# A change to a kernel

A Trainium2 kernel in Tile. Each change is traced through the code before it is run; then its result is given, and at the end why.

## The inputs

From the reference program:

~~~python
D_MODEL = 1024
BATCH = 1
SEQ = 256
DEPTH = 2
GRID_W = 64
CTX_LEN = 256
D_FF = 2816
N_SUB = 3
N_MOD = 3 * N_SUB
FFN_HALF = 0.5
NORM_EPS = 1e-6
ROPE_THETA = 10000.0
DEEP_ALPHA = (2 * DEPTH) ** 0.25
DEEP_BETA = (8 * DEPTH) ** -0.25
A_HEADS = 8
A_KV = 2
A_HD = 64
WINDOW = 128
BLOCK = 128
B_HEADS = 4
B_DK = 128
B_DV = 128
CONV_K = 5
CHUNK = 64
C_HEADS = 8
C_KV = 2
C_HD = 128
Q_BLOCK = 128
N_EVEN = (DEPTH + 1) // 2
N_ODD = DEPTH // 2
A_Q = A_HEADS * A_HD
A_KVW = A_KV * A_HD
B_QK = B_HEADS * B_DK
B_VW = B_HEADS * B_DV
B_QKV = 2 * B_QK + B_VW
AB_SIZES = (A_Q, A_KVW, A_KVW, B_QKV, B_VW, B_HEADS, B_HEADS, B_HEADS, B_HEADS)
AB_IN = A_Q + 2 * A_KVW + B_QKV + B_VW + 4 * B_HEADS
AB_OUT = A_Q + B_VW
C_IN = C_HEADS * C_HD + 2 * C_KV * C_HD
C_OUT = C_HEADS * C_HD
kernel_name = 'hybrid_dit_window_delta_axial_gqa'
_drawn_inputs = setup_inputs
def setup_inputs(seed: int = 0) -> dict:
    key = jax.random.key(seed)
    ks = jax.random.split(key, 24)
    f32 = jnp.float32
    nrm = lambda k, shape, sc: jax.random.normal(k, shape, f32) * sc
    dt = jnp.exp(jax.random.uniform(ks[13], (N_EVEN, 2, B_HEADS), f32, np.log(1e-3), np.log(1e-1)))
    return {
        'x': nrm(ks[0], (BATCH, SEQ, D_MODEL), 1.0),
        'c': nrm(ks[1], (BATCH, D_MODEL), 1.0),
        'ctx': nrm(ks[2], (BATCH, CTX_LEN, D_MODEL), 1.0),
        'c_ctx': nrm(ks[3], (D_MODEL,), 1.0),
        'ada_w': nrm(ks[4], (DEPTH, D_MODEL, N_MOD * D_MODEL), 0.5 * D_MODEL ** -0.5),
        'ada_b': nrm(ks[5], (DEPTH, N_MOD * D_MODEL), 0.02),
        'ln_g': 1.0 + nrm(ks[6], (DEPTH, N_SUB, D_MODEL), 0.02),
        'ln_b': nrm(ks[7], (DEPTH, N_SUB, D_MODEL), 0.02),
        'ffn_w_gu': nrm(ks[8], (DEPTH, 2, D_MODEL, 2 * D_FF), D_MODEL ** -0.5),
        'ffn_w_down': nrm(ks[9], (DEPTH, 2, D_FF, D_MODEL), DEEP_BETA * D_FF ** -0.5),
        'ab_w_in': nrm(ks[10], (N_EVEN, D_MODEL, AB_IN), D_MODEL ** -0.5),
        'ab_conv_w': nrm(ks[11], (N_EVEN, CONV_K, B_QKV), CONV_K ** -0.5),
        'ab_a_log': jnp.log(jax.random.uniform(ks[12], (N_EVEN, 2, B_HEADS), f32, 1.0, 16.0)),
        'ab_dt_bias': dt + jnp.log(-jnp.expm1(-dt)),
        'ab_gnorm': 1.0 + nrm(ks[14], (N_EVEN, B_DV), 0.02),
        'ab_sink': nrm(ks[15], (N_EVEN, A_HEADS), 0.5),
        'ab_w_out': nrm(ks[16], (N_EVEN, AB_OUT, D_MODEL), DEEP_BETA * AB_OUT ** -0.5),
        'c_w_in': nrm(ks[17], (N_ODD, D_MODEL, C_IN), D_MODEL ** -0.5),
        'c_q_norm': 1.0 + nrm(ks[18], (N_ODD, C_HD), 0.02),
        'c_k_norm': 1.0 + nrm(ks[19], (N_ODD, C_HD), 0.02),
        'c_w_out': nrm(ks[20], (N_ODD, C_OUT, D_MODEL), DEEP_BETA * C_OUT ** -0.5),
    }
def setup_inputs(seed=0):
    import zlib
    import numpy as np
    out = dict(_drawn_inputs(seed))
    spreads = {}
    factors = {'ctx': 5.439,
     'c_ctx': 2.86,
     'ada_b': 7.157,
     'ab_a_log': 7.827,
     'ab_dt_bias': 4.274,
     'ab_gnorm': 29.69,
     'ab_sink': 64.0,
     'c_q_norm': 25.892,
     'c_k_norm': 24.262}
    for name, (base, spread) in spreads.items():
        noise = np.random.default_rng([zlib.crc32(name.encode()), seed]).standard_normal(out[name].shape)
        drawn = base * np.exp(spread * noise) if base else spread * noise
        out[name] = __import__('jax').numpy.asarray(drawn.astype(out[name].dtype))
    for name, factor in factors.items():
        out[name] = (out[name] * factor).astype(out[name].dtype)
    return out
~~~

## The kernel

This version passes the check below. Parts that the changes do not touch are left out, as marked.

~~~python
from contextlib import ExitStack, contextmanager
import numpy as np
import concourse.bass as bass
import concourse.tile as tile
from concourse import mybir
from concourse._compat import with_exitstack
from concourse.masks import make_identity
F32 = mybir.dt.float32
F32R = mybir.dt.float32r
AF = mybir.ActivationFunctionType
ALU = mybir.AluOpType
AX = mybir.AxisListType
PSUM = bass.MemoryType.PSUM
DRAM = bass.MemoryType.DRAM
D = 1024
KD = 8
TOK = 512
LAT = 256
DFF = 2816
NFF = 22
HFF = 11
EPS = 1e-6
ALPHA = 4.0 ** 0.25
WR_BUFS = 2
CORE, EXT = 2, 4
LAT_TAGS = ("gu", "gu", "gu", "x")
class Backbone:
    def __init__(self, ctx, tc, io):
        self.ctx, self.tc, self.nc, self.io = ctx, tc, tc.nc, io
        pool = lambda name, bufs=1, **kw: ctx.enter_context(tc.tile_pool(name=name, bufs=bufs, **kw))
        self.pool = pool
        self.const = pool("const")
        self.res = pool("res")
        self.wts = pool("wts", reuse_waits="tile")
        self.dram = pool("dram", space=DRAM)
        self.chain, self.pending, self.ctx_tag, self.lnpool = None, None, "dn", None
        self.lat_tags = LAT_TAGS
    def new_ht(self):
        self.hi = self.res.tile([128, KD, TOK], F32R, tag="hthi", name="ht_hi")
        self.lo = self.res.tile([128, KD, TOK], F32R, tag="htlo", name="ht_lo")
    def phase_pool(self, name):
        return self.tc.tile_pool(name=name, bufs=1, reuse_waits="tile")
    @contextmanager
    def psum(self, **bufs):
        with self.tc.tile_pool(name="ps", bufs=1, space=PSUM, reuse_waits="tile") as self.ps:
            self.ps_bufs = bufs
            yield
    def bank(self, tag, name=None):
        return self.ps.tile([128, 512], F32, tag=tag, name=name or tag, bufs=self.ps_bufs[tag])
    def setup(self):
        nc, c, io = self.nc, self.const, self.io
        self.ident = c.tile([128, 128], F32, name="ident")
        make_identity(nc, self.ident)
        self.mhalf = c.tile([128, 16], F32, name="mhalf")
        nc.gpsimd.memset(self.mhalf, -0.5)
        self.phalf = c.tile([128, 16], F32, name="phalf")
        nc.gpsimd.memset(self.phalf, 0.5)
        self.st = c.tile([128, KD, 32], F32, name="st")
        nc.gpsimd.memset(self.st, 0.0)
        self.cols = c.tile([128, 18, KD, 2], F32, name="cols")
        self.lncol = c.tile([128, 2, 6, KD], F32, name="lncol")
        self.r = self.res.tile([128, 4, D], F32, tag="r", name="r")
        self.new_ht()
        self.gsc = self.dram.tile([6, 2, D], F32, name="gsc")
        cc = c.tile([16, 128], F32, name="cc")
# ... lines 66 to 68 left out
        pt = self.bank("x")
# ... lines 70 to 73 left out
        lg = c.tile([96, 128], F32, name="lg")
        nc.scalar.dma_start(out=lg[0:48], in_=io["ln_g"].rearrange("a b (k p) -> (a b k) p", p=128))
        nc.scalar.dma_start(out=lg[48:96], in_=io["ln_b"].rearrange("a b (k p) -> (a b k) p", p=128))
        pt = self.bank("x")
        nc.tensor.transpose(out=pt[:, 0:96], in_=lg, identity=self.ident[:96, :96])
        nc.vector.tensor_copy(out=self.lncol.rearrange("p a b k -> p (a b k)"), in_=pt[:, 0:96])
    def ada_steps(self, u, startup=False):
        nc, io = self.nc, self.io
# ... lines 82 to 84 left out
        def begin():
            br = self.adp.tile([128, 512], F32, tag="br", name="br", bufs=1)
            nc.gpsimd.memset(br, 0.0)
            for g in range(4):
                l, s = ls[g // 2]
                o = s * D + (g % 2) * 512
                nc.gpsimd.dma_start(
                    out=br[32 * g:32 * g + 2, :], in_=io["ada_b"][l, o:o + 512].partition_broadcast(2)
                )
            state["br"] = br
            state["pt"] = self.bank("x", "pada")
        def step(k):
            if k == 0:
                begin()
            if startup and k >= 2 and k < 6:
                wa = self.wts.tile([128, 2048], F32, tag="wr", name="wa", bufs=WR_BUFS)
            else:
                wa = self.adp.tile([128, 2048], F32, tag="wa", name="wa", bufs=2)
# ... lines 103 to 120 left out
        def end():
            rows = self.adp.tile([128, 512], F32, tag="rows", name="rows", bufs=1)
            nc.vector.tensor_tensor(out=rows, in0=state["pt"], in1=state["br"], op=ALU.add)
# ... lines 124 to 143 left out
    def load_gate(self, sub, lat_only=False):
        nc = self.nc
        self.gate = self.row.tile([128, 2, D], F32, tag="gate", name="gate", bufs=1)
        for j in range(1 if lat_only else 2):
            nc.gpsimd.dma_start(
                out=self.gate[:, j, :], in_=self.gsc[sub, j, :].partition_broadcast(128)
            )
    def load_ln(self, sub):
        nc, io = self.nc, self.io
        l, s = divmod(sub, 3)
        self.lnr = (self.lnpool or self.row).tile([128, 2, D], F32, tag="gate", name="lnr", bufs=1)
        for i, n in enumerate(("ln_g", "ln_b")):
            d = nc.gpsimd.dma_start(out=self.lnr[:, i, :], in_=io[n][l, s].partition_broadcast(128))
            self.after(d, [self.last_add])
    def mod_cols(self, sub):
# ... lines 159 to 161 left out
        A = self.const.tile([128, KD, 2], F32, tag="mA", name="mA", bufs=2)
        B = self.const.tile([128, KD, 2], F32, tag="mB", name="mB", bufs=2)
# ... lines 164 to 203 left out
    def h32(self):
        if self.lnpool:
            return self.sp.tile([128, 1024], F32, tag="ws", name="h32", bufs=2)[:, 0:LAT]
        return self.row.tile([128, LAT], F32, tag="h32", name="h32", bufs=3)
    def norm_tb(self, tb):
        nc = self.nc
        x = self.r[:, tb, :]
        st = self.const.tile([128, 2, 6], F32, tag="bns", name="bns", bufs=4)
        for h in range(2):
            nc.vector.bn_stats(out=st[:, h, :], in_=x[:, h * 512:(h + 1) * 512])
        mv = self.const.tile([128, 4], F32, tag="mv", name="mv", bufs=4)
# ... lines 215 to 219 left out
        )
    def affine_tb(self, tb, after):
        nc = self.nc
        x = self.r[:, tb, :]
        i = nc.gpsimd.tensor_tensor(out=x, in0=x, in1=self.lnr[:, 0, :], op=ALU.mult)
        self.after(i, [after])
        nc.gpsimd.tensor_tensor(out=x, in0=x, in1=self.lnr[:, 1, :], op=ALU.add)
    def load_w(self, src, eng=None):
        a, b = src.shape[1], src.shape[2]
        t = self.wts.tile([128, 2048], F32, tag="wr", name="wr", bufs=WR_BUFS)
        v = t[:, 0:a * b].rearrange("p (a b) -> p a b", a=a)
        (eng or self.nc.sync).dma_start(out=v, in_=src)
        return v
    def split_w(self, raw, ext=False, eng=None):
        a, b = raw.shape[1], raw.shape[2]
        nc = self.nc
        x, bufs = ("e", EXT) if ext else ("c", CORE)
        pool = self.wts
        if ext not in (True, False):
            pool, x, bufs = ext, "", 2
        hi = pool.tile([128, 1024], F32R, tag="wh" + x, name="wh", bufs=bufs)
        lo = pool.tile([128, 1024], F32R, tag="wl" + x, name="wl", bufs=bufs)
        hv = hi[:, 0:a * b].rearrange("p (a b) -> p a b", a=a)
        lv = lo[:, 0:a * b].rearrange("p (a b) -> p a b", a=a)
        nc.scalar.activation(out=hv, in_=raw, func=AF.Copy)
        (eng or nc.vector).tensor_tensor(out=lv, in0=raw, in1=hv.bitcast(F32), op=ALU.subtract)
        return hv, lv
    def link(self, inst):
        if self.chain is not None:
            if self.chain:
                self.after(inst, self.chain[-1:])
            self.chain.append(inst)
    def mm3(self, out, lhs, rhs, start, stop):
        nc = self.nc
        self.link(nc.tensor.matmul(out=out, lhsT=lhs[0], rhs=rhs[0], start=start, stop=False))
        self.link(nc.tensor.matmul(out=out, lhsT=lhs[0], rhs=rhs[1], start=False, stop=False))
        self.link(nc.tensor.matmul(out=out, lhsT=lhs[1], rhs=rhs[0], start=False, stop=stop))
    def proj(self, pt, hv, lv, rg, m=128):
        t0, t1 = rg
        for k in range(KD):
            self.mm3(
                pt[0:m, t0:t1], (hv[:, k, 0:m], lv[:, k, 0:m]),
                (self.hi[:, k, t0:t1], self.lo[:, k, t0:t1]), k == 0, k == KD - 1,
            )
    def ffn(self, sub, tail, lat_only=False, fill=()):
        nc, io, tc = self.nc, self.io, self.tc
# ... lines 266 to 268 left out
        NT = LAT if lat_only else TOK
        fill = list(fill)
        fp = self.fp
        raws = {}
        def weights(ch):
            p = ch // 2
            if p not in raws:
                raws.clear()
                raws[p] = [self.load_w(wgu[:, :, o + 256 * p:o + 256 * p + 256]) for o in (0, DFF)]
            cc = (ch % 2) * 128
            return [self.split_w(raws[p][q][:, :, cc:cc + 128], ch % 3 > 0) for q in range(2)]
        def evac(c, pts):
            sg = fp.tile([128, NT], F32, tag="sg", name="sg", bufs=2)
            nc.scalar.activation(out=sg, in_=pts[0][:, :NT], func=AF.Silu)
            nc.vector.tensor_tensor(out=sg, in0=sg, in1=pts[1][:, :NT], op=ALU.mult)
            nc.scalar.activation(out=h_hi[:, c, :], in_=sg, func=AF.Copy)
            nc.vector.tensor_tensor(out=h_lo[:, c, :], in0=sg, in1=h_hi[:, c, :].bitcast(F32), op=ALU.subtract)
            for _ in range(2):
                if fill:
                    fill.pop(0)()
        parts = ((0, 6), (6, 14), (14, 22))
        for n, (c0, c1) in enumerate(parts):
            h_hi = fp.tile([128, 8, NT], F32R, tag="hhi", name="hhi")
            h_lo = fp.tile([128, 8, NT], F32R, tag="hlo", name="hlo")
# ... lines 293 to 313 left out
    def down_weights(self, w, k0, k1, dh, plan):
        ws = []
        for a in range(k0, k1, 4):
            raw = self.load_w(w[:, a:min(a + 4, k1), dh * 512:(dh + 1) * 512])
            for b in range(a, min(a + 4, k1), 2):
                hv, lv = self.split_w(raw[:, b - a:b - a + 2, :], plan[b // 2] == "e")
                ws += [(hv[:, x, :], lv[:, x, :]) for x in range(hv.shape[1])]
        return ws
    def down_begin(self, w, h_hi, h_lo, order):
        ws = self.down_weights(w, 0, 4, 0, "cc")
        pts = [self.bank("dn", f"pdn{t}") for t in range(4)]
        for t in order:
            for kc in range(4):
                sl = slice(t * 128, (t + 1) * 128)
                self.mm3(pts[t], (h_hi[:, kc, sl], h_lo[:, kc, sl]), ws[kc], kc == 0, False)
        return pts, order
# ... lines 330 to 361 left out
    def add_y(self, pt, t, dh, mul, first):
# ... lines 363 to 365 left out
        tm = self.row.tile([128, 512], F32, tag="tm", name="tm", bufs=2)
# ... lines 367 to 375 left out
    def load_x(self):
        nc, io = self.nc, self.io
        nc.scalar.dma_start(out=self.r[:, 0:2, :], in_=io["x"][0].rearrange("(t p) d -> p t d", p=128))
        nc.scalar.dma_start(out=self.r[:, 2:4, :], in_=io["ctx"][0].rearrange("(t p) d -> p t d", p=128))
    def boundary(self, sub, streams=(0, 1), affine=(0, 1)):
        def norm(half):
            for tb in (2 * half, 2 * half + 1):
                self.norm_tb(tb)
        def rows(last):
            self.load_ln(sub)
            for j in affine:
                for tb in (2 * j, 2 * j + 1):
                    self.affine_tb(tb, last)
        def context():
            norm(1)
            rows(self.transpose_tb(1))
# ... lines 392 to 407 left out
    def start_context(self):
        f, self.pending = self.pending, None
        if f:
            f()
    def finish(self, sub, out):
        nc = self.nc
        V = nc.vector
        def tail(tb, operands):
# ... lines 416 to 420 left out
            st = self.const.tile([128, 2, 6], F32, tag="bns", name="bns", bufs=4)
            for h in range(2):
                V.bn_stats(out=st[:, h, :], in_=x[:, h * 512:(h + 1) * 512])
            mv = self.const.tile([128, 4], F32, tag="mv", name="mv", bufs=4)
# ... lines 425 to 437 left out
        return tail
    def ffn_phase(self, sub, fill=(), lat_only=False, pre=None, tail=None):
        with self.phase_pool("ada") as self.adp, self.phase_pool("ffn") as self.fp, self.phase_pool("row") as self.row, \
                self.psum(gu=3, x=1, dn=4):
            if pre:
                pre()
            self.ffn(sub, tail, lat_only, fill)
    def ab_setup(self):
        nc, io, c, P = self.nc, self.io, self.const, 128
        self.identR = c.tile([P, P], F32R, name="identR")
        nc.vector.tensor_copy(out=self.identR, in_=self.ident)
        self.maskR = c.tile([P, 2, P], F32R, name="maskR")
        self.tri = c.tile([P, 2, P], F32, name="tri")
        tmp = self.row.tile([P, 512], F32, tag="tm", name="tm", bufs=2)[:, 0:P]
# ... lines 452 to 463 left out
        self.ones = c.tile([P, P], F32, name="ones")
        nc.gpsimd.memset(self.ones, 1.0)
        self.sel = c.tile([64, 8], F32R, name="sel")
        V = nc.vector
# ... lines 468 to 470 left out
        cw = self.row.tile([P, 512], F32, tag="tm", name="tm", bufs=2)[0:60, 0:P]
        nc.scalar.dma_start(out=cw, in_=io["ab_conv_w"][0].rearrange("j (k p) -> (j k) p", p=P))
        pt = self.bank("x", "pcw")
        nc.tensor.transpose(out=pt[:, 0:60], in_=cw, identity=self.ident[:60, :60])
        self.cw = c.tile([P, 5, 12], F32, name="cwc")
        nc.vector.tensor_copy(out=self.cw.rearrange("p j k -> p (j k)"), in_=pt[:, 0:60])
        self.hd = c.tile([P, 2, 8], F32, name="hd")
        nc.gpsimd.dma_start(out=self.hd[:, 0], in_=io["ab_a_log"][0].rearrange("d h -> (d h)").partition_broadcast(P))
        nc.gpsimd.dma_start(out=self.hd[:, 1], in_=io["ab_dt_bias"][0].rearrange("d h -> (d h)").partition_broadcast(P))
        self.gn = c.tile([P, 1], F32, name="gn")
        nc.gpsimd.dma_start(out=self.gn, in_=io["ab_gnorm"][0].rearrange("(p o) -> p o", o=1))
        self.sink = c.tile([P, 8], F32, name="sink")
        nc.gpsimd.dma_start(out=self.sink, in_=io["ab_sink"][0].partition_broadcast(P))
    @contextmanager
    def temps(self, **bufs):
        with self.phase_pool("tmp") as self.tp:
            self.tp_bufs = bufs
            yield
    def tmp(self, tag):
        return self.tp.tile([128, 512], F32, tag=tag, name=tag, bufs=self.tp_bufs[tag])
    def sm(self, shape, name):
        return self.abc.tile(shape, F32, name=name)
    def ab_gates(self, w):
        nc, P = self.nc, 128
        sm = self.sm
        V = nc.vector
# ... lines 497 to 499 left out
        def project(hv, lv):
            pt = self.bank("g", "pg")
            self.proj(pt, hv, lv, (0, TOK), m=16)
            state["gf"] = self.tmp("m")[0:16, :]
            V.tensor_copy(out=state["gf"], in_=pt[0:16, :])
# ... lines 505 to 552 left out
        def rows():
            pt = self.bank("r", "pgr")
            for tb in range(4):
                nc.tensor.transpose(
                    out=pt[0:8, tb * P:(tb + 1) * P], in_=self.gc[:, tb, :], identity=self.ident
                )
            self.gr = self.tp.tile([64, 512], F32R, tag="gr", name="gr", bufs=1)
            nc.gpsimd.memset(self.gr.bitcast(F32), 0.0)
            V.tensor_copy(out=self.gr[0:8, :], in_=pt[0:8, :])
            V.tensor_tensor(
                out=self.gr[32:40, :], in0=pt[0:8, :], in1=self.gr[0:8, :].bitcast(F32), op=ALU.subtract
            )
        def exps():
            nc.scalar.activation(out=self.egl, in_=self.egl, func=AF.Exp)
            nc.scalar.activation(out=self.ekt, in_=self.ekt, func=AF.Exp)
            nc.scalar.activation(out=self.negegc, in_=self.gc, func=AF.Exp)
            V.tensor_scalar(out=self.negegc, in0=self.negegc, scalar1=-1.0, scalar2=None, op0=ALU.mult)
            V.tensor_tensor(out=self.aek, in0=self.a2, in1=self.ekt, op=ALU.mult)
        return project, scalars, sums, rows, exps
    def ab_conv(self, pt, ch, dst):
        nc = self.nc
        a = self.tmp("cacc")
        w = lambda j: self.cw[:, j, ch:ch + 1]
        nc.scalar.activation(out=a, in_=pt, func=AF.Copy, scale=w(2))
        av = a.rearrange("p (s t) -> p s t", s=2)
        pv = pt.rearrange("p (s t) -> p s t", s=2)
        for j in (0, 1, 3, 4):
            o = j - 2
            t0, t1 = max(0, -o), LAT - max(0, o)
            nc.vector.scalar_tensor_tensor(
                out=av[:, :, t0:t1], in0=pv[:, :, t0 + o:t1 + o], scalar=w(j), in1=av[:, :, t0:t1],
                op0=ALU.mult, op1=ALU.add,
            )
        nc.scalar.activation(out=dst, in_=a, func=AF.Silu)
    def ab_tok(self, src, name):
        pt = self.bank("x", name)
        for tb in range(4):
            self.nc.tensor.transpose(
                out=pt[:, tb * 128:(tb + 1) * 128], in_=src[:, tb * 128:(tb + 1) * 128], identity=self.ident
            )
        return pt
    def ab_ssq(self, pt, out):
        nc = self.nc
        sq = self.tmp("sq")
        for tb in range(4):
            sl = slice(tb * 128, (tb + 1) * 128)
            nc.scalar.activation(out=sq[:, sl], in_=pt[:, sl], func=AF.Square, accum_out=out[:, tb:tb + 1])
    def ab_pow(self, out, in_, e):
        nc = self.nc
        n = int(np.prod(in_.shape[1:]))
        ex = {-0.5: self.mhalf, 0.5: self.phalf}[e]
        nc.gpsimd.tensor_tensor(out=out, in0=in_, in1=ex[:, 0:n].rearrange("p (t h) -> p t h", h=in_.shape[2]), op=ALU.pow)
    def ab_proj(self):
        nc, io, P = self.nc, self.io, 128
        V = nc.vector
        w = io["ab_w_in"][0].rearrange("(k p) f -> p k f", p=P)
        L = self.long
        self.skT = skT = L.tile([P, 4, TOK], F32, name="skT")
        self.sqT = sqT = L.tile([P, 2, 4, TOK], F32, name="sqT")
        self.skt = skt = L.tile([P, 4, 4, P], F32, name="skt")
# ... lines 613 to 619 left out
        jobs += [(2304 + P * h, 0) for h in range(4)] + [(1792 + P * h, 0) for h in range(4)]
        ws, raws = [], {}
        def need(n):
            while len(ws) <= min(n, len(jobs) - 1):
                c0, ext = jobs[len(ws)]
                if c0 == 2816:
                    ws.append(self.split_w(self.load_w(w[:, :, c0:c0 + 16]), True))
                    continue
                p = c0 - (c0 % 256)
                if p not in raws:
                    raws.clear()
                    raws[p] = self.load_w(w[:, :, p:p + 256])
                eng = nc.gpsimd if c0 < 1280 or c0 >= 1792 and c0 < 2304 else None
                ws.append(self.split_w(raws[p][:, :, c0 - p:c0 - p + P], bool(ext), eng))
            return ws[min(n, len(jobs) - 1)]
        def chunk(n, tag="pm"):
            need(n + 1)
            pt = self.bank(tag, "pproj")
            self.proj(pt, *ws[n], (0, TOK))
            return pt
        def k_tok(h):
            pk = self.ab_tok(skT[:, h, :], "pkt")
            nc.scalar.activation(out=skt[:, :, h, :], in_=pk.rearrange("p (t x) -> p t x", t=4), func=AF.Copy)
            self.ab_ssq(pk, ssk[:, :, h])
        def q_tok(h):
            self.ab_ssq(self.ab_tok(sqT[:, 0, h, :], "pqt"), ssq[:, :, h])
        project, scalars, sums, rows, exps = self.ab_gates(w)
        self.rope = self.abc.tile([P, 2, 2, 32], F32, name="ropea")
        nc.gpsimd.dma_start(out=self.rope, in_=io["rope_a"].rearrange("(t p) c f -> p t c f", p=P))
        need(3)
        pts = []
        for n in range(4):
            pts.append(self.bank("r" if n > 1 else "pm", "pproj"))
            self.proj(pts[n], *ws[n], (0, LAT))
        self.start_context()
        nc.gpsimd.dma_start(out=self.xs, in_=self.r)
        for n in range(4):
            need(4 + n // 2)
            self.proj(pts[n], *ws[n], (LAT, TOK))
            self.ab_conv(pts[n], 4 + n, skT[:, n, :])
            if n:
                k_tok(n - 1)
        self.vt = vt = L.tile([P, 4, 4, P], F32, tag="gate", name="vt", bufs=1)
        project(*need(4))
        scalars()
        k_tok(3)
        V.tensor_scalar(out=ssk, in0=ssk, scalar1=EPS, scalar2=None, op0=ALU.add)
        self.ab_pow(rk, ssk, -0.5)
        self.ab_pow(rki, ssk, 0.5)
        for h in range(4):
            pt = chunk(5 + h, "pm" if h else "q")
            self.ab_conv(pt, h, sqT[:, 0, h, :])
            if h:
                q_tok(h - 1)
# ... lines 674 to 682 left out
                rows()
        for h in range(4):
            pt = chunk(9 + h)
            zt = self.tmp("m")
            nc.scalar.activation(out=zt, in_=pt, func=AF.Copy)
            nc.sync.dma_start(out=self.zscr[h], in_=zt)
            if h == 0:
                q_tok(3)
# ... lines 691 to 693 left out
        self.ab_pow(self.rq, ssq, -0.5)
        V.tensor_scalar(out=self.rq, in0=self.rq, scalar1=float(P) ** -0.5, scalar2=None, op0=ALU.mult)
        self.ab_solve_begin()
        vTs = []
        def v_tok(h):
            pv = self.ab_tok(vTs[h], "pvt")
            V.tensor_tensor(
                out=vt[:, :, h, :], in0=pv.rearrange("p (t x) -> p t x", t=4),
                in1=rki[:, :, h].unsqueeze(2).to_broadcast([P, 4, P]), op=ALU.mult,
            )
        for h in range(4):
            pt = chunk(13 + h)
            vTs.append(self.tmp("vT"))
            self.ab_conv(pt, 8 + h, vTs[h])
            zt = self.tmp("m")
            nc.sync.dma_start(out=zt, in_=self.zscr[h])
            nc.scalar.activation(out=zt, in_=zt, func=AF.Silu)
            nc.sync.dma_start(out=self.zscr[h], in_=zt)
            if h:
                v_tok(h - 1)
        return lambda: v_tok(3)
    def ab_gram(self, h):
        nc, P = self.nc, 128
        V = nc.vector
        skT, sqT = self.skT, self.sqT
        atp = self.wts.tile([P, 2, 4, P], F32R, tag="whe", name="AT", bufs=EXT).bitcast(F32)
        ptp = self.wts.tile([P, 2, 4, P], F32R, tag="wle", name="PT", bufs=EXT).bitcast(F32)
# ... lines 721 to 723 left out
        for tb in range(4):
            sl = slice(tb * P, (tb + 1) * P)
            nc.tensor.matmul(out=pG[:, sl], lhsT=skT[:, h, sl], rhs=skT[:, h, sl], start=True, stop=True)
            nc.tensor.matmul(out=pQ[:, sl], lhsT=skT[:, h, sl], rhs=sqT[:, 0, h, sl], start=True, stop=True)
# ... lines 728 to 736 left out
        for d in (1, 0):
            u = 4 * d + h
            pr = prs[1 - d]
            nc.tensor.matmul(
                out=pr.rearrange("p (t x) -> p t x", t=4), lhsT=self.identR,
                rhs=self.maskR[:, d].unsqueeze(1).to_broadcast([P, 4, P]),
                start=False, stop=True, skip_group_check=True,
            )
            E = self.tmp("E")
            E3 = E.rearrange("p (t x) -> p t x", t=4)
            for tb in range(4):
                nc.scalar.activation(
                    out=E3[:, tb, :], in_=pr[:, tb * P:(tb + 1) * P], func=AF.Exp, bias=self.neggc[:, tb, u:u + 1]
                )
            for tb in range(4):
# ... lines 752 to 761 left out
            for b in range(4):
                s32 = slice(32 * b, 32 * b + 32)
                nc.sync.dma_start(
                    out=self.scr_out[u, :, b].rearrange("t j i -> j t i"), in_=src[s32, :, s32]
                )
                nc.gpsimd.memset(self.AT[u][s32, :, s32], 0.0)
    def ab_solve_begin(self):
        nc, P = self.nc, 128
        W = self.sp.tile([P, 32, 32], F32, tag="ws", name="W", bufs=2)
        X = self.sp.tile([P, 32, 32], F32, tag="ws", name="X", bufs=2)
        nc.gpsimd.memset(X, 0.0)
        nc.gpsimd.memset(X.rearrange("p a b -> p (a b)")[:, ::33], 1.0)
        nc.sync.dma_start(out=W.rearrange("p a b -> p (a b)"), in_=self.scr_out.rearrange("u t b j i -> (u t b) (j i)"))
        self.W, self.X, self.solved = W, X, 0
    def ab_solve(self, n):
        nc, P = self.nc, 128
        V, W, X = nc.vector, self.W, self.X
        for j in range(self.solved, min(self.solved + n, 31)):
            m, k = j + 1, 31 - j
            pv = self.aw.tile([P, 256], F32, tag="prd", name="prd", bufs=1)[:, 0:m * k].rearrange("p (a b) -> p a b", a=m)
            V.tensor_tensor(
                out=pv, in0=X[:, 0:m, j:j + 1].to_broadcast([P, m, k]),
                in1=W[:, j:j + 1, j + 1:32].to_broadcast([P, m, k]), op=ALU.mult,
            )
            V.tensor_tensor(out=X[:, 0:m, j + 1:32], in0=X[:, 0:m, j + 1:32], in1=pv, op=ALU.subtract)
            self.solved = j + 1
            if j == 30:
                nc.sync.dma_start(
                    out=self.scr_in.rearrange("u t b j i -> (u t b) (j i)"), in_=X.rearrange("p a b -> p (a b)")
                )
    def ab_attn_proj(self, last):
        nc, io, P = self.nc, self.io, 128
        V = nc.vector
        w = io["ab_w_in"][0].rearrange("(k p) f -> p k f", p=P)
        ar = self.res.tile([P, 8, TOK], F32, tag="r", name="ar")
        self.qT, self.kz = ar[:, 0:4], ar[:, 4:8]
        self.va_tok = self.abc.tile([P, 4, 2, 64], F32, name="va_tok")
        rope = self.rope
        for v in range(4):
            z = slice(64, P) if v % 2 == 0 else slice(0, 64)
            nc.gpsimd.memset(self.kz[z, v, :], 0.0)
        tmp = lambda: self.aw.tile([P, 512], F32, tag="m", name="m", bufs=3)
        def rot(dst, src, tb, n):
            if tb >= 2:
                nc.scalar.activation(out=dst, in_=src, func=AF.Copy)
                return
            co, si = (rope[:, tb, i, :].unsqueeze(1).to_broadcast([P, n, 32]) for i in range(2))
            t = tmp()
            t1 = t[:, 0:32 * n].rearrange("p (h x) -> p h x", h=n)
            t2 = t[:, 256:256 + 32 * n].rearrange("p (h x) -> p h x", h=n)
            x1, x2 = src[:, :, 0:32], src[:, :, 32:64]
            V.tensor_tensor(out=t1, in0=x1, in1=co, op=ALU.mult)
            V.tensor_tensor(out=t2, in0=x2, in1=si, op=ALU.mult)
            V.tensor_tensor(out=dst[:, :, 0:32], in0=t1, in1=t2, op=ALU.subtract)
            V.tensor_tensor(out=t1, in0=x1, in1=si, op=ALU.mult)
            V.tensor_tensor(out=t2, in0=x2, in1=co, op=ALU.mult)
            V.tensor_tensor(out=dst[:, :, 32:64], in0=t1, in1=t2, op=ALU.add)
        def weights(p):
            raw = self.load_w(w[:, :, 256 * p:256 * p + 256])
            return [self.split_w(raw[:, 4 * x:4 * x + 4, :], self.aw if p == 0 else False) for x in range(2)]
        order = (2, 0, 1)
        ws = {2: weights(2)}
        done = [last]
        for n, p in enumerate(order):
            for tb in range(4):
                sl = slice(tb * P, (tb + 1) * P)
                if tb == 1 and n < 2:
                    ws[order[n + 1]] = weights(order[n + 1])
                pt = self.bank("pm", "pat")
                for k in range(KD):
                    hv, lv = ws[p][k // 4]
                    self.mm3(
                        pt[:, 0:256], (self.hi[:, k, sl], self.lo[:, k, sl]),
                        (hv[:, k % 4, :], lv[:, k % 4, :]), k == 0, k == KD - 1,
                    )
                if p < 2:
                    q = tmp()[:, 0:256]
                    rot(q.rearrange("p (h x) -> p h x", h=4), pt[:, 0:256].rearrange("p (h x) -> p h x", h=4), tb, 4)
                    def finish(p=p, sl=sl, q=q):
                        pq = self.bank("x", "pqT")
                        for c in range(2):
                            nc.tensor.transpose(
                                out=pq[:, c * P:(c + 1) * P], in_=q[:, c * P:(c + 1) * P], identity=self.ident
                            )
                        nc.scalar.activation(
                            out=self.qT[:, 2 * p:2 * p + 2, sl], in_=pq[:, 0:256].rearrange("p (c x) -> p c x", c=2),
                            func=AF.Copy,
                        )
                else:
                    nc.scalar.activation(
                        out=self.va_tok[:, tb].rearrange("p a b -> p (a b)"), in_=pt[:, P:2 * P], func=AF.Copy
                    )
                    t = tmp()[:, 0:P]
                    rot(t.rearrange("p (h x) -> p h x", h=2), pt[:, 0:P].rearrange("p (h x) -> p h x", h=2), tb, 2)
                    def finish(sl=sl, t=t):
                        pk = self.bank("x", "pkT")
                        nc.tensor.transpose(out=pk[:, 0:P], in_=t, identity=self.ident)
                        for v in range(4):
                            src = slice(64 * (v // 2), 64 * (v // 2) + 64)
                            dst = slice(64 * (v % 2), 64 * (v % 2) + 64)
                            if v % 3:
                                nc.scalar.activation(out=self.kz[dst, v, sl], in_=pk[src, 0:P], func=AF.Copy)
                            else:
                                V.tensor_copy(out=self.kz[dst, v, sl], in_=pk[src, 0:P])
                done.pop()()
                done.append(finish)
                self.ab_solve(3)
        self.ab_solve(31)
        done.pop()()
    def split_o(self, c, sl, src):
        nc = self.nc
        nc.scalar.activation(out=self.hi[:, c, sl], in_=src, func=AF.Copy)
        nc.vector.tensor_tensor(
            out=self.lo[:, c, sl], in0=src, in1=self.hi[:, c, sl].bitcast(F32), op=ALU.subtract
        )
    def attn_a(self):
        nc, P = self.nc, 128
        V = nc.vector
        items = [(tb, h) for tb in (2, 3, 0, 1) for h in range(8)]
        state = {}
        def scores(tb, h):
            sl = slice(tb * P, (tb + 1) * P)
            k0 = 0 if tb < 2 else LAT
            nk = TOK - k0
            s = self.bank("dn", "pS")[:, 0:nk]
            nc.tensor.matmul(
                out=s, lhsT=self.qT[:, h // 2, sl], rhs=self.kz[:, 2 * (h // 4) + h % 2, k0:TOK], start=True, stop=True
            )
            if tb < 2:
                m0 = P * (1 - tb)
                nc.tensor.matmul(
                    out=s[:, m0:m0 + P], lhsT=self.identR, rhs=self.maskR[:, 1 - tb],
                    start=False, stop=True, skip_group_check=True,
                )
            st = self.abc.tile([P, 8], F32, tag="ast", name="ast", bufs=6)
# ... lines 897 to 908 left out
        def turn(tb, h):
            pe, nb, b0 = state[tb, h]
            pP = self.bank("dn", "pP")
            for b in range(nb):
                nc.tensor.transpose(out=pP[:, b * P:(b + 1) * P], in_=pe[:, b * P:(b + 1) * P], identity=self.ident)
            pT = self.tmp("pT")[:, 0:nb * P]
            if h % 2:
                nc.scalar.activation(out=pT, in_=pP[:, 0:nb * P], func=AF.Copy)
            else:
                V.tensor_copy(out=pT, in_=pP[:, 0:nb * P])
            state[tb, h] = (pT, nb, b0)
        def values(tb, h):
# ... lines 921 to 925 left out
            for b in range(nb):
                nc.tensor.matmul(
                    out=pO[64 * half:64 * half + 64, 0:P], lhsT=self.va_tok[:, b0 + b, kv, :],
                    rhs=pT[:, b * P:(b + 1) * P], start=(b == 0), stop=(b == nb - 1),
                    tile_position=(0, 64 * half),
                )
            if half:
                self.split_o(h // 2, slice(tb * P, (tb + 1) * P), pO[:, 0:P])
        def slot(i):
            if i < 32:
                scores(*items[i])
            if 0 <= i - 2 < 32:
                turn(*items[i - 2])
            if 0 <= i - 3 < 32:
                values(*items[i - 3])
        return [lambda i=i: slot(i) for i in range(35)]
    def delta_inverse(self):
        nc, P = self.nc, 128
        V = nc.vector
        flat = lambda t: t.rearrange("p t x -> p (t x)")
        cube = lambda t: t.rearrange("p (t x) -> p t x", t=4)
        self.xv = self.tp.tile([P, 4, 512], F32, name="xv")
        nc.gpsimd.memset(self.xv, 0.0)
        state = {}
        units = [4 * d + h for h in range(4) for d in range(2)]
        def load(n):
            u = units[n]
            a = cube(self.xv[:, n % 4])
            for b in range(4):
                s32 = slice(32 * b, 32 * b + 32)
                (nc.sync if b % 2 else nc.gpsimd).dma_start(
                    out=a[s32, :, s32], in_=self.scr_in[u, :, b].rearrange("t j i -> j t i")
                )
        def begin(n):
# ... lines 960 to 970 left out
            N = self.tmp("va")
            nc.scalar.activation(out=N, in_=pN, func=AF.Copy)
            state[n] = (xT, N, xT)
        def step(n, it):
            xT, N, Z = state[n]
            pZ = self.bank("sc", "pZ")
            for tb in range(4):
                nc.tensor.matmul(
                    out=pZ[:, tb * P:(tb + 1) * P], lhsT=N[:, tb * P:(tb + 1) * P], rhs=Z[:, tb, :],
                    start=True, stop=True,
                )
            Zn = self.AT[units[n]] if it == 2 else cube(self.tmp("o"))
            V.tensor_tensor(out=Zn, in0=xT, in1=cube(pZ), op=ALU.subtract)
            state[n] = (xT, N, Zn)
# ... lines 985 to 995 left out
    def delta_scan(self):
        nc, P = self.nc, 128
        V = nc.vector
        hs = lambda t, h: t[:, h * P:(h + 1) * P]
        order = ((2, 3, 0, 1), (3, 2, 1, 0))
        S, Sd = [None, None], [None, None]
        pO, cnt = {}, {}
        zero = self.abc.tile([P, P], F32R, name="zeroR")
        V.tensor_scalar(out=zero, in0=self.ident, scalar1=0.0, scalar2=None, op0=ALU.mult)
# ... lines 1005 to 1037 left out
        def update(s, d):
# ... lines 1039 to 1041 left out
            if s < 3:
# ... lines 1043 to 1045 left out
                if s == 0:
                    Sd[d] = self.sp.tile([P, 2, TOK], F32, tag="ws", name=f"S{d}", bufs=2)
# ... lines 1048 to 1064 left out
            for h in range(4):
                if s:
                    nc.tensor.matmul(
                        out=hs(pO[tb], h), lhsT=self.sqT[:, d, h, sl], rhs=hs(So, h),
                        start=False, stop=True, skip_group_check=True,
                    )
                nc.tensor.matmul(
                    out=hs(pO[tb], h), lhsT=self.PT[4 * d + h][:, tb, :], rhs=hs(va[d], h),
                    start=False, stop=True, skip_group_check=True,
                )
            cnt[tb] += 1
        jobs, outs = [], {}
        for s in range(4):
            for f in (keys, solve, update):
                for d in range(2):
                    if f is not keys or s:
                        jobs.append(lambda f=f, s=s, d=d: f(s, d))
                    else:
                        f(s, d)
            if s % 2:
                for d in range(2):
                    tb = order[d][s]
                    outs[tb] = {}
                    jobs.append(lambda tb=tb: self.delta_norm(tb, pO.pop(tb), outs[tb]))
                if s == 1:
                    late = [lambda tb=order[d][s]: self.delta_out(tb, outs[tb]) for d in range(2)]
                else:
                    end = [lambda tb=order[d][s]: self.delta_out(tb, outs[tb]) for d in range(2)]
            if s == 2:
                jobs[-2:-2] = late
        return jobs, end
    def delta_norm(self, tb, pO, state):
        nc, P = self.nc, 128
        V = nc.vector
# ... lines 1099 to 1101 left out
        st = self.abc.tile([P, 3, 4], F32, tag="dst", name="dst", bufs=2)
        V.tensor_reduce(out=st[:, 0], in_=sq.rearrange("p (h x) -> p h x", h=4), axis=AX.X, op=ALU.add)
        rq = self.rq[:, tb, :]
        V.tensor_tensor(out=st[:, 1], in0=rq, in1=rq, op=ALU.mult)
        V.tensor_tensor(out=st[:, 0], in0=st[:, 0], in1=st[:, 1], op=ALU.mult)
        V.tensor_scalar(out=st[:, 0], in0=st[:, 0], scalar1=1.0 / P, scalar2=EPS, op0=ALU.mult, op1=ALU.add)
        nc.gpsimd.tensor_tensor(out=st[:, 1], in0=st[:, 0], in1=self.mhalf[:, 0:4], op=ALU.pow)
        V.tensor_tensor(out=st[:, 2], in0=st[:, 1], in1=rq, op=ALU.mult)
# ... lines 1110 to 1114 left out
    def delta_out(self, tb, state):
        nc, P = self.nc, 128
        V = nc.vector
        sl = slice(tb * P, (tb + 1) * P)
        z = self.tmp("z")
        i = nc.sync.dma_start(
            out=z.rearrange("p (h x) -> p h x", h=4), in_=self.zscr[:, :, sl].rearrange("h p x -> p h x")
        )
        self.after(i, [state["i"]])
        pt = self.bank("sc", "pOT")
        for h in range(4):
            nc.tensor.transpose(out=pt[:, h * P:(h + 1) * P], in_=state["o"][:, h * P:(h + 1) * P], identity=self.ident)
        V.scalar_tensor_tensor(out=z, in0=pt, scalar=self.gn, in1=z, op0=ALU.mult, op1=ALU.mult)
        z3 = z.rearrange("p (h x) -> p h x", h=4)
        nc.scalar.activation(out=self.hi[:, 4:8, sl], in_=z3, func=AF.Copy)
        V.tensor_tensor(out=self.lo[:, 4:8, sl], in0=z3, in1=self.hi[:, 4:8, sl].bitcast(F32), op=ALU.subtract)
    def ab_phase(self, sub=1):
        tc, nc, io = self.tc, self.nc, self.io
        P = 128
        self.xs = self.dram.tile([P, 4, D], F32, name="xs")
        self.scr_out = self.dram.tile([8, 4, 4, 32, 32], F32, name="scr_out")
        self.scr_in = self.dram.tile([8, 4, 4, 32, 32], F32, name="scr_in")
        self.zscr = self.dram.tile([4, P, TOK], F32, name="zscr")
        wo = io["ab_w_out"][0].rearrange("(k p) f -> p k f", p=P)
        with ExitStack() as st:
            with self.phase_pool("abl") as self.long, self.phase_pool("abc") as self.abc, \
                    self.phase_pool("abs") as self.sp:
                with self.psum(pm=2, x=2, g=1, q=1, r=2):
                    self.ctx_tag, self.lnpool = "x", self.long
                    with self.temps(cacc=2, sq=2, vT=2, E=2, sT=1, m=2):
                        last = self.ab_proj()
                        self.ctx_tag, self.lnpool = "dn", None
                        last()
                    with self.phase_pool("aw") as self.aw:
                        self.ab_attn_proj(lambda: None)
                self.new_ht()
                st.enter_context(self.psum(O=2, sc=2, dn=4))
                with self.temps(z=2, va=2, o=3, pexp=3, pT=2):
                    att = self.attn_a()
                    inv = self.delta_inverse()
                    for i, f in enumerate(inv):
                        f()
                        if i % 2 and att:
                            att.pop(0)()
                    jobs, end = self.delta_scan()
                    n, m = len(att), len(jobs)
                    for i, f in enumerate(jobs):
                        f()
                        while att and (n - len(att)) * m < (i + 1) * n:
                            att.pop(0)()
                    for f in att:
# ... lines 1166 to 1169 left out
            with self.phase_pool("aor") as self.row:
                self.r = self.res.tile([P, 4, D], F32, tag="r", name="r")
# ... lines 1172 to 1176 left out
    def after(self, inst, others):
        ins = inst.ins
        for o in others:
            self.tc.add_manual_dep(
                ins, o.ins.name,
                mybir.DependencyInfo(mybir.DependencyClass.NoSync, mybir.DependencyReason.DATA),
                reason="activation table order",
            )
    def mixer_c(self):
        nc, io, P = self.nc, self.io, 128
        V = nc.vector
        w = io["c_w_in"][0].rearrange("(k p) f -> p k f", p=P)
        L = self.long
        qT = L.tile([P, 8, LAT], F32, name="qT")
        kT = L.tile([P, 2, TOK], F32, name="kT")
        vt = L.tile([P, 4, 2, P], F32, name="vtok")
        gam = L.tile([P, 2, P], F32, name="gam")
        nc.gpsimd.dma_start(out=gam[:, 0], in_=io["c_q_norm"][0].partition_broadcast(P))
        nc.gpsimd.dma_start(out=gam[:, 1], in_=io["c_k_norm"][0].partition_broadcast(P))
        rope = L.tile([P, 2, 2, 64], F32, name="ropec")
        nc.gpsimd.dma_start(out=rope, in_=io["rope_c"].rearrange("(t p) c f -> p t c f", p=P))
        def norm_rot(pt, tb, which):
            p3 = pt[:, 0:256].rearrange("p (h x) -> p h x", h=2)
            st = L.tile([P, 3, 2], F32, tag="cst", name="cst", bufs=4)
# ... lines 1201 to 1212 left out
            ov = o.rearrange("p (h x) -> p h x", h=2)
            co, si = (rope[:, tb, i, :].unsqueeze(1).to_broadcast([P, 2, 64]) for i in range(2))
            t = self.tmp("ct")
            t1, t2, t3, t4 = (t[:, 128 * i:128 * i + 128].rearrange("p (h x) -> p h x", h=2) for i in range(4))
# ... lines 1217 to 1225 left out
        for p in (0, 1, 2, 3, 4, 5):
            if p == 2:
                self.start_context()
            ntb = 2 if p < 4 else 4
            raw = self.load_w(w[:, :, 256 * p:256 * p + 256])
            ws = [self.split_w(raw[:, 4 * x:4 * x + 4, :], p % 3 > 0) for x in range(2)]
            pts = []
            for tb in range(ntb):
                sl = slice(tb * P, (tb + 1) * P)
                pts.append(self.bank("pm", "pct"))
                for k in range(KD):
# ... lines 1237 to 1255 left out
        for h in range(8):
            kv = h // 4
            for tb in range(2):
# ... lines 1259 to 1261 left out
                st = L.tile([P, 4], F32, tag="cst2", name="cst2", bufs=4)
# ... lines 1263 to 1279 left out
    def c_phase(self, sub=4):
        tc, io = self.tc, self.io
        with self.phase_pool("cl") as self.long, self.phase_pool("cr") as self.row, \
                self.temps(csq=2, cx=3, ct=2, cpe=3, cpT=3), self.psum(pm=2, x=1, s=2, p=2, o=1):
            self.mixer_c()
        with self.phase_pool("cor") as self.row, \
                self.psum(gu=3, x=1, dn=4):
            self.load_gate(sub, True)
            self.down(
                io["c_w_out"][0].rearrange("(k p) f -> p k f", p=128), self.hi, self.lo, 1.0, True, 2,
                self.boundary(sub, (0,), (0,)), ("ccee", "eeee"),
            )
# ... lines 1292 to 1294 left out
    def pre():
        b.setup()
        b.load_x()
        for f in ada(0, True):
            f()
        b.mod_cols(0)
        for j in (0, 1):
            b.transpose_tb(j)
# ... lines 1303 to 1308 left out
INS = [
# ... lines 1310 to 1312 left out
def rope_table(head_dim):
    n = head_dim // 4
    inv = np.float32(10000.0) ** (-np.arange(n, dtype=np.float32) / np.float32(n))
    t = np.arange(LAT)
    ang = np.concatenate(
        [(t // 64).astype(np.float32)[:, None] * inv, (t % 64).astype(np.float32)[:, None] * inv], axis=-1
    )
    return np.stack([np.cos(ang), np.sin(ang)], axis=1).astype(np.float32)
def kernel(**inputs):
# ... lines 1322 to 1324 left out
    arrays, io = {}, {}
# ... lines 1326 to 1328 left out
    for name, a in data.items():
        arrays[f"in_{name}_dram"] = a
        io[name] = nc.dram_tensor(f"in_{name}_dram", a.shape, mybir.dt.from_np(a.dtype), kind="ExternalInput").ap()
    out = nc.dram_tensor("out_0_dram", (1, LAT, D), F32, kind="ExternalOutput").ap()
# ... lines 1333 to 1337 left out
~~~

## The check

Each version is built for the chip and then run in the instruction-level simulator with its race detector on. The run must end, and the outputs must be finite and agree with the reference within bounds. A version can fail by a data race, a semaphore race, a deadlock, NaN or inf, wrong values, a read of memory that it has not written, or a refusal by the build. The simulator fills memory that was never written with NaN and refuses most reads of bytes that still belong to an earlier tile. Tile gives a tile its slot at its first write; tiles of one tag take their slots in the order in which the code first writes them, while other ready work may be reordered; a deadlock over slots is found when the kernel is built.

## Change 1, to the kernel above

~~~diff
--- before.py
+++ after.py
@@ -583,7 +583,7 @@
                 out=av[:, :, t0:t1], in0=pv[:, :, t0 + o:t1 + o], scalar=w(j), in1=av[:, :, t0:t1],
                 op0=ALU.mult, op1=ALU.add,
             )
-        nc.scalar.activation(out=dst, in_=a, func=AF.Silu)
+        return nc.scalar.activation(out=dst, in_=a, func=AF.Silu)
     def ab_tok(self, src, name):
         pt = self.bank("x", name)
         for tb in range(4):
@@ -629,11 +629,11 @@
                 if p not in raws:
                     raws.clear()
                     raws[p] = self.load_w(w[:, :, p:p + 256])
-                eng = nc.gpsimd if c0 < 1280 or c0 >= 1792 and c0 < 2304 else None
+                eng = nc.gpsimd if c0 < 1280 else None
                 ws.append(self.split_w(raws[p][:, :, c0 - p:c0 - p + P], bool(ext), eng))
             return ws[min(n, len(jobs) - 1)]
         def chunk(n, tag="pm"):
-            need(n + 1)
+            need(n + (n != 12))
             pt = self.bank(tag, "pproj")
             self.proj(pt, *ws[n], (0, TOK))
             return pt
@@ -683,6 +683,8 @@
                 rows()
         for h in range(4):
             pt = chunk(9 + h)
+            if h == 3:
+                wkv = self.ab_attn_weights(2)
             zt = self.tmp("m")
             nc.scalar.activation(out=zt, in_=pt, func=AF.Copy)
             nc.sync.dma_start(out=self.zscr[h], in_=zt)
@@ -694,6 +696,8 @@
         self.ab_pow(self.rq, ssq, -0.5)
         V.tensor_scalar(out=self.rq, in0=self.rq, scalar1=float(P) ** -0.5, scalar2=None, op0=ALU.mult)
         self.ab_solve_begin()
+        self.ab_attn_begin()
+        self.ab_attn_proj((2,), {2: wkv}, None, lambda: self.tmp("m"), lambda: need(13))
         vTs = []
         def v_tok(h):
             pv = self.ab_tok(vTs[h], "pvt")
@@ -704,10 +708,12 @@
         for h in range(4):
             pt = chunk(13 + h)
             vTs.append(self.tmp("vT"))
-            self.ab_conv(pt, 8 + h, vTs[h])
+            i = self.ab_conv(pt, 8 + h, vTs[h])
+            self.after(i, [self.last_exp])
             zt = self.tmp("m")
             nc.sync.dma_start(out=zt, in_=self.zscr[h])
-            nc.scalar.activation(out=zt, in_=zt, func=AF.Silu)
+            i = nc.scalar.activation(out=zt, in_=zt, func=AF.Silu)
+            self.after(i, [self.last_exp])
             nc.sync.dma_start(out=self.zscr[h], in_=zt)
             if h:
                 v_tok(h - 1)
@@ -745,7 +751,7 @@
             E = self.tmp("E")
             E3 = E.rearrange("p (t x) -> p t x", t=4)
             for tb in range(4):
-                nc.scalar.activation(
+                self.last_exp = nc.scalar.activation(
                     out=E3[:, tb, :], in_=pr[:, tb * P:(tb + 1) * P], func=AF.Exp, bias=self.neggc[:, tb, u:u + 1]
                 )
             for tb in range(4):
@@ -789,18 +795,22 @@
                 nc.sync.dma_start(
                     out=self.scr_in.rearrange("u t b j i -> (u t b) (j i)"), in_=X.rearrange("p a b -> p (a b)")
                 )
-    def ab_attn_proj(self, last):
-        nc, io, P = self.nc, self.io, 128
-        V = nc.vector
-        w = io["ab_w_in"][0].rearrange("(k p) f -> p k f", p=P)
+    def ab_attn_begin(self):
+        nc, P = self.nc, 128
         ar = self.res.tile([P, 8, TOK], F32, tag="r", name="ar")
         self.qT, self.kz = ar[:, 0:4], ar[:, 4:8]
         self.va_tok = self.abc.tile([P, 4, 2, 64], F32, name="va_tok")
-        rope = self.rope
         for v in range(4):
             z = slice(64, P) if v % 2 == 0 else slice(0, 64)
             nc.gpsimd.memset(self.kz[z, v, :], 0.0)
-        tmp = lambda: self.aw.tile([P, 512], F32, tag="m", name="m", bufs=3)
+    def ab_attn_weights(self, p, pool=False):
+        w = self.io["ab_w_in"][0].rearrange("(k p) f -> p k f", p=128)
+        raw = self.load_w(w[:, :, 256 * p:256 * p + 256])
+        return [self.split_w(raw[:, 4 * x:4 * x + 4, :], pool if p == 0 else False) for x in range(2)]
+    def ab_attn_proj(self, order, ws, pool, tmp, then=lambda: None):
+        nc, io, P = self.nc, self.io, 128
+        V = nc.vector
+        rope = self.rope
         def rot(dst, src, tb, n):
             if tb >= 2:
                 nc.scalar.activation(out=dst, in_=src, func=AF.Copy)
@@ -816,17 +826,14 @@
             V.tensor_tensor(out=t1, in0=x1, in1=si, op=ALU.mult)
             V.tensor_tensor(out=t2, in0=x2, in1=co, op=ALU.mult)
             V.tensor_tensor(out=dst[:, :, 32:64], in0=t1, in1=t2, op=ALU.add)
-        def weights(p):
-            raw = self.load_w(w[:, :, 256 * p:256 * p + 256])
-            return [self.split_w(raw[:, 4 * x:4 * x + 4, :], self.aw if p == 0 else False) for x in range(2)]
-        order = (2, 0, 1)
-        ws = {2: weights(2)}
-        done = [last]
+        done = [lambda: None]
         for n, p in enumerate(order):
             for tb in range(4):
                 sl = slice(tb * P, (tb + 1) * P)
-                if tb == 1 and n < 2:
-                    ws[order[n + 1]] = weights(order[n + 1])
+                if tb == 1 and n + 1 < len(order):
+                    ws[order[n + 1]] = self.ab_attn_weights(order[n + 1], pool)
+                if tb == 3:
+                    then()
                 pt = self.bank("pm", "pat")
                 for k in range(KD):
                     hv, lv = ws[p][k // 4]
@@ -865,8 +872,8 @@
                                 V.tensor_copy(out=self.kz[dst, v, sl], in_=pk[src, 0:P])
                 done.pop()()
                 done.append(finish)
-                self.ab_solve(3)
-        self.ab_solve(31)
+                if p < 2:
+                    self.ab_solve(4)
         done.pop()()
     def split_o(self, c, sl, src):
         nc = self.nc
@@ -1146,7 +1153,9 @@
                         self.ctx_tag, self.lnpool = "dn", None
                         last()
                     with self.phase_pool("aw") as self.aw:
-                        self.ab_attn_proj(lambda: None)
+                        self.ab_attn_proj(
+                            (0, 1), {0: self.ab_attn_weights(0, self.aw)}, self.aw, lambda: self.aw.tile([P, 512], F32, tag="m", name="m", bufs=3)
+                        )
                 self.new_ht()
                 st.enter_context(self.psum(O=2, sc=2, dn=4))
                 with self.temps(z=2, va=2, o=3, pexp=3, pT=2):
~~~

### Trace

1. Hunks in order.
- `ab_conv` returns its Silu.
- `need` sends the v-chunk subtracts to VectorE (tags `wlc`/`wle`).
- `chunk(12)` stops prefetching job 13.
- At z chunk `h == 3`, `wkv = self.ab_attn_weights(2)` uses tags `wr`, `whc`, `wlc`.
- After `ab_solve_begin`, `ab_attn_begin` (tag `r`, `va_tok`) and `ab_attn_proj((2,), ...)` (banks `pm`, `x`; tag `m` of `temps`) are called.
- Two Silus per v head get NoSync edges to `last_exp`, which `ab_gram` sets.
- `ab_attn_proj` is split, takes `order, ws, pool, tmp, then`, and solves 4 steps per trip only when `p < 2`.
- `ab_phase` calls it with `(0, 1)`.

2. Names. `self.last_exp` is set in `ab_gram` and read in the v loop. The calls of `ab_gram` are in left-out lines of `ab_proj`, but `ab_solve_begin` loads `scr_out`, which `ab_gram` fills, and precedes the v loop. `self.rope` is made before `need(3)`. `qT`, `kz` and `va_tok` come from `ab_attn_begin`, ahead of both projection calls. Each closes.

3. Job numbers. The offsets give k at 0-3, gates at 4 (`project(*need(4))`), q at 5-8 (`chunk(5 + h)`), z at 9-12 and v at 13-16. `need(n + (n != 12))` gives `need(12)` at n = 12, and `ws[12]` already exists from `chunk(11)`. `then` runs `need(13)`, so `ws[13]` exists; `chunk(13)` runs `need(14)`. At n = 16, `need(17)` is clipped by `len(jobs) - 1`. Indices hold.

4. Raw slots `wr`, 2 buffers. Order: z at 2304, z at 2560, wkv at 512, v at 1792, v at 2048. The wkv raw takes the slot of z 2304, whose last split is job 10. The v 1792 raw takes that of z 2560, last read by jobs 11 and 12, split earlier. `raws.clear()` drops only the dictionary entry. The wkv raw is 8 x 256 = 2048 floats, exactly the tile.

5. Core slots `whc`/`wlc`, `CORE` = 2. First writes go `ws[11]`, `ws[12]`, wkv0, wkv1, `ws[13]`, `ws[14]`. The first two are released by the projections of chunks 11 and 12, both issued before wkv. Does `need(13)` at `tb == 3`, written before the last matmuls on wkv, wait on itself? `ws[13]` needs wkv0 released, which needs the `tb == 3` matmuls. Those read `self.hi`, `self.lo` and wkv and write a `pm` bank; nothing in them reads `ws[13]`. The bank comes from the `tb == 1` tile, freed by the ACT copy into `va_tok` and the VectorE `rot`. As other ready work may be reordered around the blocked split, the graph has no cycle.

6. Tag `m`, now 2 slots where `aw` gave 3. For `tb = 0`, the first write is to rot's scratch R0 (`t1`), then to the result T0. For `tb = 1`: R1, then T1. R0 takes slot A, T0 slot B. R1 takes A once T0 has been computed. T1 must take B, held by T0 until the transpose in `finish(0)`, which the code issues after T1's writes. Is this a deadlock? The transpose needs T0, `ident` and an `x` bank, and none needs T1. PE is not stuck behind T1 either: the matmuls written before that transpose are those of `tb = 1`, with their own `pm` bank. It can therefore be ordered first, and T1 follows. For `tb = 2` there is no scratch: T2 takes A after R1. T3 takes B after `finish(1)`. The trailing `done.pop()()` reads T3, and the v loop's `zt` tiles follow. It closes, though with no spare slot.

7. Contents of T. For `tb < 2`, `rot` writes `0:32` and `32:64` of both heads, so all 128 columns. For `tb >= 2` the Copy covers all. The transpose reads only `t` = columns 0 to 127. Scratch columns 0-63 and 256-319 are written before use.

8. PSUM. `pm` and `x` exist with 2 banks each in `psum(pm=2, x=2, g=1, q=1, r=2)`, and the call lies inside that block. Each `pt` starts its group with `k == 0`. The Trainium skill's PSUM page says one group's `first_mm` clears bits over the whole bank and written quadrants; each bank here has one group at a time, and a `pm` bank moves on only after its readers. VectorE's `rot` takes one PSUM and one SBUF operand, so the page's limit of one PSUM tensor input holds.

9. Tag `r`. `ar` replaces `self.r` earlier than before. The last printed use of the residual in `ab_proj` is `nc.gpsimd.dma_start(out=self.xs, in_=self.r)`, after `start_context`. `ar`'s first write is the `kz` memset, which waits for the release of `r`, DMA completion included. The left-out lines 674-682 and 691-693 cannot be read for another use.

10. `kz` halves. The memset clears 64:128 for v even and 0:64 for v odd; `finish` writes the other half for each `sl`. All four token blocks run in the first call. `qT` blocks 0-1 and 2-3 come from p = 0 and 1 in the second. `attn_a` therefore meets full tiles.

11. Solve count. Eight trips of `ab_solve(4)` give 4, 8, ..., 28, then min(32, 31) = 31, so `j == 30` runs and `scr_in` is stored. `self.aw` is touched only there and in the second call, inside its `with`. In the first call `p < 2` is false, so the absent `aw` is not read.

12. NoSync edges. Both ends are ScalarE instructions, and the page on PSUM says that the ScalarE queue is strict FIFO. The Exp is written earlier and takes no v data, so no cycle arises. The edges carry order only; the v Silu does not read E.

13. Second call. `{0: ab_attn_weights(0, self.aw)}` puts p = 0 in `aw`; at n = 0, `tb == 1` loads p = 1 into core slots after `ws[15]` and `ws[16]`, already consumed. Its `tmp` has 3 slots.

14. VectorE subtract in place of GpSimd: both inputs and the output are SBUF tiles on partitions 0-127, so the skill's different-quadrant hang does not arise. `va_tok` is 2 KiB in `abc`, as before, so its total is unchanged.

15. Forecast. No fault follows from the printed lines. The riskiest access is T1's write into the second `m` slot, with `need(13)` next; both are closed by matmuls or transposes that do not depend on the waiting write (`nc.tensor.transpose(out=pk[:, 0:P], in_=t, ...)`). A pass is expected, with a slot deadlock as the remaining risk.

Verdict before the run: it passes the check (chance of passing: 83 in 100).

### Result

The version passed the check.

## Why change 1 passed

A near version deadlocked:

~~~text
DeadlockException: Deadlock detected!
Tile r_6204 (needed by I-6205, InstDMACopy from kernel.py::1178) is waiting for a slot of tag 'r' (without tag= or offset=, a tile's tag is its name) of pool 'res' (bufs=1); all of that tag's slots are held by ar_4019.
Tile wr_4224 (needed by I-4225, InstDMACopy from kernel.py::231) is waiting for a slot of tag 'wr' (without tag= or offset=, a tile's tag is its name) of pool 'wts' (bufs=2); all of that tag's slots are held by wr_3916, wr_4025.
Tile wh_4031 (needed by I-4033, InstActivation from kernel.py::244) is waiting for a slot of tag 'whc' of pool 'wts' (bufs=2); all of that tag's slots are held by wh_3918, wh_4027.
[cut]
~~~

From that version to this one (the hunks that bear on the fault; 2 others are left out):

~~~diff
--- before.py
+++ after.py
@@ -634,5 +634,5 @@
             return ws[min(n, len(jobs) - 1)]
         def chunk(n, tag="pm"):
-            need(n + 1)
+            need(n + (n != 12))
             pt = self.bank(tag, "pproj")
             self.proj(pt, *ws[n], (0, TOK))
@@ -684,4 +684,6 @@
         for h in range(4):
             pt = chunk(9 + h)
+            if h == 3:
+                wkv = self.ab_attn_weights(2)
             zt = self.tmp("m")
             nc.scalar.activation(out=zt, in_=pt, func=AF.Copy)
@@ -696,5 +698,5 @@
         self.ab_solve_begin()
         self.ab_attn_begin()
-        self.ab_attn_proj((2,), None, lambda: self.tmp("m"))
+        self.ab_attn_proj((2,), {2: wkv}, None, lambda: self.tmp("m"), lambda: need(13))
         vTs = []
         def v_tok(h):
@@ -822,8 +827,4 @@
             V.tensor_tensor(out=t2, in0=x2, in1=co, op=ALU.mult)
             V.tensor_tensor(out=dst[:, :, 32:64], in0=t1, in1=t2, op=ALU.add)
-        def weights(p):
-            raw = self.load_w(w[:, :, 256 * p:256 * p + 256])
-            return [self.split_w(raw[:, 4 * x:4 * x + 4, :], pool if p == 0 else False) for x in range(2)]
-        ws = {order[0]: weights(order[0])}
         done = [lambda: None]
         for n, p in enumerate(order):
@@ -831,5 +832,7 @@
                 sl = slice(tb * P, (tb + 1) * P)
                 if tb == 1 and n + 1 < len(order):
-                    ws[order[n + 1]] = weights(order[n + 1])
+                    ws[order[n + 1]] = self.ab_attn_weights(order[n + 1], pool)
+                if tb == 3:
+                    then()
                 pt = self.bank("pm", "pat")
                 for k in range(KD):
~~~

The place most likely to break is the two-slot `whc`/`wlc` order (`CORE` = 2). The rule comes from the check's text: tiles of one tag get their slots at first write, in code order.

In the near version `chunk(12)` ran `need(13)`, so the core order was `ws[11]`, `ws[12]`, `ws[13]`, wkv0, wkv1. `ws[13]` and wkv0 filled both slots, and wkv1 needed the slot of `ws[13]`. That slot is freed only by `chunk(13)`, whose `pm` bank comes after the four banks of the key/value projection. Each of those needs wkv1 for `k` 4 to 7. That is the cycle.

The message fits: `wh_4031` waits while `wh_3918` and `wh_4027` hold `whc`. Likely these are wkv1, `ws[13]` and wkv0, and `wr_3916`, `wr_4025` are their raws. The waits on `wr_4224` and `r_6204` are likely consequences. The printed part of the message does not show the `pm` link.

Now `need(n + (n != 12))` holds job 13 back, and `wkv = self.ab_attn_weights(2)` is written first. It reuses the slots of `ws[11]` and `ws[12]`, whose matmuls are already issued. `then()` at `tb == 3` lets `ws[13]` wait only for matmuls that do not need it.

On a chip. No chip run of this version is shown, and a pass in the simulator leaves that open.

The trace in hindsight. One detail of step 1 is false: the v jobs carry `ext` 0 in `(1792 + P * h, 0)`, so their subtracts write tag `wlc` only, not `wle`. Nothing later rests on it. Step 5 decided it: the order `ws[11]`, `ws[12]`, wkv0, wkv1, `ws[13]`, `ws[14]` recounts correctly with two slots, and `need(13)` waits only on matmuls over wkv0. Step 15 puts tag `m` ahead of this, though the near run broke in `whc`; it does name `need(13)` next. The result settles both slot doubts, steps 5 and 6, for the build. Steps 2, 3 and 9 rested partly on left-out lines of `ab_proj`: the calls of `ab_gram`, part of the job list, and any further use of `self.r`.

To carry over. When a projection moves ahead of a loop that prefetches weights, list the first writes of each shared weight tag in code order. Check that no prefetched tile holds a slot the moved work needs while that tile's own consumer comes after the moved work.
